# A change to a kernel

A Trainium2 kernel in raw Bass. Each change is traced through the code before it is run; then its result is given, and at the end why.

## The inputs

From the reference program:

~~~python
D_MODEL = 1024
BATCH = 1
SEQ = 512
DEPTH = 1
D_MIX = D_MODEL
GLA_WIDTH = D_MIX // 2
GLA_HEADS = 4
GLA_DV = GLA_WIDTH // GLA_HEADS
GLA_DK = GLA_DV // 2
GLA_KW = GLA_HEADS * GLA_DK
GLA_GATE_RANK = 16
GLA_TAU = 16.0
GLA_CHUNK = 64
ATT_WIDTH = D_MIX - GLA_WIDTH
ATT_HEADS = 8
ATT_HD = ATT_WIDTH // ATT_HEADS
ROT_DIM = ATT_HD // 4
ROPE_THETA = 500000.0
DILATED_PATTERNS = ((128, 1), (512, 4), (2048, 16))
ATT_BLOCK = 128
D_FF = 2816
EPS = 1e-6
IN_SIZES = (GLA_KW, GLA_KW, GLA_WIDTH, GLA_WIDTH, GLA_GATE_RANK, ATT_WIDTH, ATT_WIDTH, ATT_WIDTH)
D_IN = GLA_KW * 2 + GLA_WIDTH * 2 + GLA_GATE_RANK + ATT_WIDTH * 3
kernel_name = "hymba_gla_dilated_macaron_layer"
_drawn_inputs = setup_inputs
def setup_inputs(seed: int = 0) -> dict:
    key = jax.random.key(seed)
    ks = jax.random.split(key, 20)
    f32 = jnp.float32
    def nrm(k, shape, fan_in):
        return jax.random.normal(k, shape, f32) * (fan_in ** -0.5)
    def gain(k, shape):
        return 1.0 + 0.02 * jax.random.normal(k, shape, f32)
    x = jax.random.normal(ks[0], (BATCH, SEQ, D_MODEL), f32)
    positions = jnp.broadcast_to(jnp.arange(SEQ, dtype=jnp.int32)[None, :], (BATCH, SEQ))
    return {
        "x": x,
        "positions": positions,
        "ffn1_norm": gain(ks[1], (DEPTH, D_MODEL)),
        "ffn1_w1": nrm(ks[2], (DEPTH, D_MODEL, D_FF), D_MODEL),
        "ffn1_w3": nrm(ks[3], (DEPTH, D_MODEL, D_FF), D_MODEL),
        "ffn1_w2": nrm(ks[4], (DEPTH, D_FF, D_MODEL), D_FF),
        "mix_norm": gain(ks[5], (DEPTH, D_MODEL)),
        "w_in": nrm(ks[6], (DEPTH, D_MODEL, D_IN), D_MODEL),
        "gla_w_a2": nrm(ks[7], (DEPTH, GLA_GATE_RANK, GLA_KW), GLA_GATE_RANK),
        "gla_b_a": 0.01 * jax.random.normal(ks[8], (DEPTH, GLA_KW), f32),
        "gla_out_norm": gain(ks[9], (DEPTH, GLA_WIDTH)),
        "att_out_norm": gain(ks[10], (DEPTH, ATT_WIDTH)),
        "w_out": nrm(ks[11], (DEPTH, D_MIX, D_MODEL), D_MIX),
        "ffn2_norm": gain(ks[12], (DEPTH, D_MODEL)),
        "ffn2_w1": nrm(ks[13], (DEPTH, D_MODEL, D_FF), D_MODEL),
        "ffn2_w3": nrm(ks[14], (DEPTH, D_MODEL, D_FF), D_MODEL),
        "ffn2_w2": nrm(ks[15], (DEPTH, D_FF, D_MODEL), D_FF),
        "final_norm": gain(ks[16], (D_MODEL,)),
    }
def setup_inputs(seed=0):
    import zlib
    import numpy as np
    out = dict(_drawn_inputs(seed))
    spreads = {}
    factors = {'ffn1_norm': 4.655,
     'gla_b_a': 25.91,
     'gla_out_norm': 156.916,
     'att_out_norm': 87.273,
     'ffn2_norm': 25.359,
     'final_norm': 23.348}
    for name, (base, spread) in spreads.items():
        noise = np.random.default_rng([zlib.crc32(name.encode()), seed]).standard_normal(out[name].shape)
        drawn = base * np.exp(spread * noise) if base else spread * noise
        out[name] = __import__('jax').numpy.asarray(drawn.astype(out[name].dtype))
    for name, factor in factors.items():
        out[name] = (out[name] * factor).astype(out[name].dtype)
    return out
~~~

## The kernel

This version passes the check below. Parts that the changes do not touch are left out, as marked.

~~~python
import math
from contextlib import ExitStack
import numpy as np
import concourse.bass as bass
from concourse import mybir
F32 = mybir.dt.float32
F32R = mybir.dt.float32r
I32 = mybir.dt.int32
U32 = mybir.dt.uint32
ALU = mybir.AluOpType
ACT = mybir.ActivationFunctionType
P = 128
D = 1024
S = 512
KC = D // P
ST = S // P
# ... lines 17 to 19 left out
GLA_W, GLA_H, GLA_DV, GLA_DK, GLA_KW, GLA_RANK, CHUNK = 512, 4, 128, 64, 256, 16, 64
# ... lines 21 to 26 left out
T_GQ, T_GK, T_GR, T_AQ, T_AK, T_GA = 0, 2, 4, 8, 9, 16
UP_W, A_W, V_W = 2 * D, 2 * D, 4 * S
FFN_UNITS = FT + 2 * KC
FFN_TILES = 2 * FT + 2 * KC
MIX_UNITS = 4 + 2 + 2 + 4 + 4
# ... lines 32 to 37 left out
SEVEN = {(0, 0): (6, 7, 8, 9, 10, 11), (0, 12): tuple(range(10)), (2, 0): (5, 6, 7, 8, 9, 10, 11),
         (2, 12): tuple(range(10))}
TOKEN_SUMS = {0: {1: (0,), 2: (1,), 3: (2, 3)}, 2: {0: (0,), 1: (1,), 2: (2, 3)}}
PAIRS = KC // 2
QUAD = 4 * P
B22_AT, B21_AT, B11_AT, B12_AT = 0, QUAD, 2 * QUAD, 3 * QUAD
UP_AT = {(0, 0): B11_AT, (0, 1): B12_AT, (1, 0): B21_AT, (1, 1): B22_AT}
G_FFN1, G_MIX, G_FFN2, G_FINAL, G_GLA, G_ATT, G_BA = 0, 8, 16, 24, 32, 36, 40
N_GAINS = 42
C_ID, C_ONE, C_FREQ, C_SGN, C_EPS = 0, 128, 256, 257, 258
N_CONST = 259
M_STRIP, M_TRI, M_SCAN = 0, 512, 1024
N_MASKS = 1536
# ... lines 51 to 56 stand in the diff
MOVES_BEFORE = {2: range(0, 5), 3: range(5, 11), 4: range(11, MOVES)}
SHARED_FROM = 8
NORM = {0: 0, 2: 3}
GLA_BANKS = (0, 1, 4, 5)
ATT_BANKS = (6, 2, 3, 7)
TILE_STEPS = (0, 1, 2, 4, 5, 7)
HEAD_STEPS = (0, 0, 1, 1, 2, 3, 4, 4, 5, 6)
PART_STEPS = (7, 8, 10, 11, 12, 13, 13, 14)
MAGIC = 1.5 * 2.0 ** 23
TWO_PI = (6.28125, 0.00193500518798828125, 2 * math.pi - 6.28125 - 0.00193500518798828125)
SCORE_SCALE = HD ** -0.5
FAR = -1e30
def layer_program(nc, xw_dram, positions, gains_in, up1, down1, w_proj, w_ga, w_v, w_a2, w_o, up2, down2,
                  const_in, masks_in, final_gain, out):
    ctx = ExitStack()
    with ctx:
        def sb(name, shape, dt=F32, scope=ctx):
            return scope.enter_context(nc.sbuf_tensor(name, shape, dt))
        def sem(name):
            return ctx.enter_context(nc.semaphore(name))
        def ffn_hidden(n):
            scope = ExitStack()
            g_hi = sb(f"g_hi{n}", [P, PARTS[0][1], S], F32R, scope)
            g_lo = sb(f"g_lo{n}", [P, PARTS[0][1], S], F32R, scope)
            scope.close()
            return g_hi, g_lo
        hidden_mem = {1: ffn_hidden(1)}
        early = ExitStack()
        sb("under_early", [P, (2 * PARTS[0][1] - 4) * S], F32, early)
        pos_i = sb("pos_i", [P, S], I32, early)
        early.close()
        mix_low = ExitStack()
        projT = sb("projT", [P, 17, S], F32, mix_low)
        v_gla = sb("v_gla", [P, ST, GLA_W], F32, mix_low)
        gt = [[sb(f"gt{n}_{p}", [P, S], F32, mix_low) for p in range(2)] for n in range(1)]
        gt1_0 = sb("gt1_0", [P, S], F32, mix_low)
        mix_low.close()
        cat_low = ExitStack()
        sb("under_cat_lo", [P, T_GR, S], F32, cat_low)
        cat_lo = sb("cat_lo", [P, GLA_H, S], F32R, cat_low)
# ... lines 97 to 102 stand in the diff
        h_hi, h_lo = h_both[:, 0, :, :], h_both[:, 1, :, :]
        w_hi = [sb(f"w_hi{j}", [P, UP_W], F32R) for j in range(2)]
        w_lo = [sb(f"w_lo{j}", [P, UP_W], F32R) for j in range(2)]
        x = sb("x", [P, KC, S + 2 * P])
        raw = [sb(f"raw{j}", [P, UP_W]) for j in range(2)]
        const = sb("const", [P, N_CONST])
        masks = sb("masks", [P, N_MASKS])
        snap_gate = [masks[:, j * S:(j + 1) * S] for j in range(2)]
        snap_up = masks[:, 2 * S:3 * S]
        gains = sb("gains", [P, N_GAINS, 1])
        credit = sb("credit", [P, 1])
        wa2 = sb("wa2", [P, GLA_KW])
        rstd = sb("rstd", [P, S])
        rstd_tok = sb("rstd_tok", [P, ST])
        nrm = sb("nrm", [P, 3, ST])
# ... lines 118 to 125 left out
        def ffn_memory(n):
            scope = ExitStack()
            gate = sb(f"gate{n}", [P, S], F32, scope)
            prod = sb(f"prod{n}", [P, S], F32, scope)
            above = ExitStack()
            sums = sb(f"tok_sums{n}", [P, 2, 4, PAIRS, S // 2], F32R, above)
            above.close()
            if n == 2:
                token = (sb("x_tok", [P, ST, D], F32, scope),
                         sb("tok_sq", [P, 2 * ST], F32, scope), sb("tok_ms", [P, ST], F32, scope),
                         sb("x_blocks", [P, ST, D], F32, scope))
            scope.close()
            tok_sums[n] = sums
            return (*hidden_mem[n], gate, prod), token if n == 2 else None
        tok_sums = {}
        ffn_mem = {1: ffn_memory(1)[0]}
        mix = ExitStack()
        gt.append([gt1_0, sb("gt1_1", [P, S], F32, mix)])
        gt.append([sb(f"gt2_{p}", [P, S], F32, mix) for p in range(2)])
        negm = sb("negm", [P, 4 * ATT_H], F32, mix)
        den = sb("den", [P, 4 * ATT_H], F32, mix)
# ... lines 147 to 153 stand in the diff
        late = ExitStack()
        k_tok = sb("k_tok", [P, 2 * ST, P], F32, late)
        k_blocks = sb("k_blocks", [P, 2 * ST, P], F32, late)
        state = [sb(f"state{p}", [P, NCH, GLA_DV], F32, late) for p in range(2)]
        att_g = [sb(f"att_g{g}", [P, S], F32, late) for g in range(GLA_H)]
        raw_ga = sb("raw_ga", [P, KC, GA_COLS], F32, late)
        w_gate = sb("w_gate", [P, KC, GA_COLS], F32, late)
# ... lines 161 to 166 stand in the diff
        ffn_mem[2], (x_tok, tok_sq, tok_ms, x_blocks) = ffn_memory(2)
        ps = [ctx.enter_context(nc.psum_tensor(f"bank{b}", [P, S], F32)) for b in range(8)]
        xw_in = [sem(f"xw_in{j}") for j in range(KC - 1)]
        gains_in_sem = sem("gains_landed")
        const_landed = sem("const_landed")
        warm_zero = sem("warm_zero")
        pos_landed = sem("pos_landed")
        w_in = [sem(f"w_in{j}") for j in range(2)]
        first_round = sem("first_round")
        first_split = sem("first_split")
        first_sq = sem("first_sq")
        first_sum = sem("first_sum")
        masks_landed = sem("masks_landed")
# ... lines 180 to 215 left out
        rope_tab = sem("rope_tab")
        rope_scaled = sem("rope_scaled")
        rope_shuf = sem("rope_shuf")
        rope_cos = sem("rope_cos")
        rope_sin = sem("rope_sin")
        rope_done = sem("rope_done")
        z_done = sem("z_done")
        z_out = sem("z_out")
        act_step = sem("act_step")
        log_done = sem("log_done")
        gr_done = sem("gr_done")
        s_done = sem("s_done")
# ... lines 228 to 233 stand in the diff
        dve_step = sem("dve_step")
        b_done = sem("b_done")
        eb_done = sem("eb_done")
        tail_done = sem("tail_done")
        et_done = sem("et_done")
        gla_ready = sem("gla_ready")
        k_turned = sem("k_turned")
        k_moved = sem("k_moved")
        dve_scaled = sem("dve_scaled")
        act_scaled = sem("act_scaled")
        cat_round = sem("cat_round")
        cat_ready = sem("cat_ready")
# ... lines 246 to 287 left out
        U_MIX, U_FFN2 = FFN_UNITS, FFN_UNITS + MIX_UNITS
# ... lines 289 to 295 left out
        first_half = [u + sum(v < u for v in sevens) for u in range(N_UNITS)]
# ... lines 297 to 311 left out
        def in_tokens(layer, kind, a):
            return layer == 2 and kind == "down" and a > 0
        def ffn_phases(u0, t0):
            out = []
            for a, b in PARTS:
                out.append(("up", u0, t0, b - a, a))
                u0, t0 = u0 + b - a, t0 + 2 * (b - a)
                out.append(("down", u0, t0, KC, a))
                u0, t0 = u0 + KC, t0 + KC
            return out
        def hidden(phase):
            return next(b - a for a, b in PARTS if a == phase[4])
        def head_tiles(p):
            return (o_hi[:, p, :], o_lo[:, p, :]) if p < 2 else (h_hi[:, 4 + p, :], h_lo[:, 4 + p, :])
        def att_values(t, h):
            return x[:, 2 * t + h // 4, S + HD * (h % 4):S + HD * (h % 4 + 1)]
        def final_gains(lo, hi):
            return x[:, lo // (2 * P):hi // (2 * P), S:S + 2 * P]
        def quarters(tokens):
            return tokens.rearrange("p (a f) -> p a f", f=2 * P)
        def strips(s):
            out, at = [], 0
            for i in ATT_TILES[s % PER_PAIR]:
                out.append((i, slice(at, at + P * (i + 1))))
                at += P * (i + 1)
            return out
        def strip_width(s):
            return strips(s)[-1][1].stop
# ... lines 340 to 349 stand in the diff
            for base in (0, U_FFN2):
                if base <= u < base + FFN_UNITS:
                    for kind, u0, _, n, a in ffn_phases(base, 0):
                        if u0 <= u < u0 + n:
                            return UP_W if kind == "up" else P * next(b - c for c, b in PARTS if c == a)
            return UP_W
        @block.sync
        def _(sp):
            def load(u, i, src):
                if not (isinstance(i, int) and u + 2 * i < 2):
                    sp.wait_ge(w_split, split_count(u - 2) if isinstance(i, int) else first_half[u] - 1 + 2 * i)
                sp.dma_start(raw[u % 2][:, 0:src.shape[-1]], src).then_inc(w_in[u % 2], 16)
            def up_phase(u0, n, source):
                if u0 == 0:
                    for m in range(KC):
                        sp.dma_start(x[:, m, :], xw_dram[m]).then_inc(xw_in[m] if m < KC - 1 else w_in[0], 16)
                    load(1, 0, source(1))
                    sp.dma_start(const[:], const_in).then_inc(const_landed, 16)
                    sp.dma_start(wa2[:], w_a2).then_inc(const_landed, 16)
                    sp.dma_start(pos_i[:], positions.partition_broadcast(P)).then_inc(pos_landed, 16)
                for f in range(2 if u0 == 0 else 0, n):
                    load(u0 + f, 0, source(f))
            def phase(u0, n, source):
                with sp.Fori(0, n // 2) as i:
                    for j in range(2):
                        load(u0 + j, i, source(2 * i + j))
            def ffn(base, up, down):
                for kind, u0, _, n, a in ffn_phases(base, 0):
                    if kind == "up":
                        up_phase(u0, n, lambda f: up[f + a])
                    elif u0 == U_LAST:
                        for v in range(LAST_UNITS):
                            load(u0 + v, 0, down[1][v])
                            if v == 2:
                                sp.dma_start(x[:, 0:4, S:S + 2 * P], final_gain.rearrange("o (a f) -> (o a) f", f=2 * P)
                                             .partition_broadcast(P)).then_inc(gain_landed, 16)
                    else:
                        phase(u0, n, lambda m: down[0 if a == 0 else 1][m])
            ffn(0, up1, down1)
            sp.wait_ge(tile_out, BANK_CREDIT + FFN_TILES - KC)
            sp.dma_start(masks[:], masks_in).then_inc(masks_landed, 16)
# ... lines 391 to 398 stand in the diff
                cols = slice(half * S, half * S + S)
                sp.wait_ge(fin_done, n + 1)
                sp.dma_start(out[t][:, cols], x_tok[:, t, cols]).then_inc(stored, 16)
            sp.wait_ge(fin_last, 1)
            sp.dma_start(out[ST - 1][:, 0:HALF], x_tok[:, ST - 1, 0:HALF]).then_inc(stored, 16)
            sp.wait_ge(fin_done, 2 * ST - 1)
            sp.dma_start(out[ST - 1][:, S:S + HALF], x_tok[:, ST - 1, S:S + HALF]).then_inc(stored, 16)
            sp.wait_ge(stored, 16 * (2 * ST + 2))
        @block.gpsimd
        def _(pool):
            count = [0]
            def step(ins):
                count[0] += 1
                ins.then_inc(pool_step, 1)
                pool.wait_ge(pool_step, count[0])
# ... lines 414 to 432 left out
            for n in range(2 * ST):
                pool.wait_ge(rope_scaled, 2)
                pool.wait_ge(rope_shuf, n + 1)
                t = T_AQ + n
                nc.gpsimd.tensor_tensor(projT[:, t, :], projT[:, t, :], rope_c[:], ALU.mult).then_inc(rope_cos, 1)
        @block.scalar
        def _(act):
# ... lines 440 to 450 left out
            def round_sums(u, side):
                act.wait_ge(w_sums, 4 * sevens.index(u) + 4)
                hi = w_hi[(first_half[u] + side) % 2]
                at = QUAD if side else 2 * QUAD
                nc.scalar.activation(hi[:, at:at + 2 * QUAD].rearrange("p (a f) -> p a f", f=2 * P),
# ... lines 456 to 493 left out
            def ffn(layer, base, tbase, g_hi, gate, prod, next_gain):
                gb = FT * (layer // 2)
                sums, gain = tok_sums[1 + layer // 2], G_FFN2 if layer else G_FFN1
                def scale_pair(p):
# ... lines 498 to 500 left out
                    elif layer == 0:
# ... lines 502 to 510 left out
                for kind, u0, t0, n, a in ffn_phases(base, tbase):
# ... lines 512 to 536 left out
                    def up_phase():
                        made = TOKEN_SUMS[layer] if a == 0 else {}
                        for f in range(n + 1):
# ... lines 540 to 545 left out
                            elif u0 == 0 and f == 1:
# ... lines 547 to 590 left out
                    if in_tokens(layer, kind, a):
                        continue
                    if kind == "up":
# ... lines 594 to 626 left out
            U, T = U_MIX - 1, T_MIX
# ... lines 628 to 651 left out
            for n in range(4):
                act.wait_ge(tile_out, BANK_CREDIT + T + 9)
                nc.scalar.activation(projT[:, T_GR + n, :], projT[:, T_GR + n, :], ACT.Silu).then_inc(gr_done, 1)
# ... lines 655 to 665 left out
            def move_tile(n, w):
# ... lines 667 to 669 left out
                nc.scalar.activation(projT[:, T_AQ + 2 * n + w, :], ps[w][:], ACT.Copy).then_inc(tile_out, 1)
# ... lines 671 to 683 left out
            def exp_scores(s):
                for e in range(2):
                    act.wait_ge(s_masked, 2 * s + e + 1)
                    for i, cols in strips(s):
                        q = stat(s, i, e)
                        strip = probs[s % PROB_BUFS][e][:, cols]
# ... lines 690 to 695 left out
                    act.wait_ge(tile_done, tiles)
                    act.wait_ge(w_in[u % 2], 16 * (u // 2 + 1))
                nc.scalar.activation(w_hi[slot_of(u)][:, cols], raw[u % 2][:, cols],
                                     ACT.Copy).then_inc(quarter_round if q < 3 else w_round, 1)
            def scale_scalar(s):
                act.wait_ge(rden_done, s + 1)
                for e in range(2):
                    if on_scalar(s, e):
                        for i, cols in strips(s):
                            q = stat(s, i, e)
                            strip = probs[s % PROB_BUFS][e][:, cols]
                            ins = nc.scalar.activation(strip, strip, ACT.Copy, scale=rden[:, q:q + 1])
                        ins.then_inc(act_scaled, 1)
# ... lines 709 to 716 stand in the diff
            def high_concat(g):
                act.wait_ge(gla_scaled, g + 1)
                nc.scalar.activation(cat_hi[:, g, :], o_gla[g][:], ACT.Copy).then_inc(cat_round, 1)
            def high_heads(p):
                act.wait_ge(pv_done, PER_PAIR * (p + 1))
                nc.scalar.activation(sq_att[p], ps[6 + p % 2][:], ACT.Square).then_inc(att_squared, 1)
                nc.scalar.activation(head_tiles(p)[0], ps[6 + p % 2][:], ACT.Copy,
                                     scale=gains[:, G_ATT + p, :]).then_inc(att_round, 1)
            move_tile(0, 1)
            split_next(U + 9, 0, T + 19)
            for k in range(ATT_STEPS + 2):
                if k in TILE_STEPS:
                    tile = 2 + TILE_STEPS.index(k)
# ... lines 730 to 741 stand in the diff
                    split_next(U + 9 + n, 0, T + 19 + 2 * n)
                if 7 <= k < 11:
                    round_quarter(U + 14, k - 7, T + 25)
                if 1 <= k <= GLA_H:
                    high_concat(k - 1)
                if k in (7, 10, 12):
                    high_heads((7, 10, 12).index(k))
            nc.scalar.activation(credit[:], ones[:, 0:1], ACT.Ln)
            high_heads(3)
            act.wait_ge(att_sums_done, 1)
            nc.scalar.activation(rstd[:], ps[7][:], ACT.Ln, bias=const[:, C_EPS:C_EPS + 1],
                                 scale=1.0 / ATT_W).then_inc(att_ln, 1)
# ... lines 754 to 778 left out
            for t in range(ST):
# ... lines 780 to 790 left out
            act.wait_ge(tok_rstd, ST)
            act.wait_ge(tok_weighed, 1)
            for q in range(2):
                cols = slice(q * HALF, q * HALF + HALF)
                nc.scalar.activation(x_tok[:, ST - 1, cols], ffn_mem[2][3][:, cols], ACT.Copy,
                                     scale=nrm[:, 1, ST - 1:ST]).then_inc(fin_last, 1)
            act.wait_ge(fin_last, 2)
            act.dma_start(out[ST - 1][:, HALF:S], x_tok[:, ST - 1, HALF:S]).then_inc(stored, 16)
            act.wait_ge(fin_done, 2 * ST)
            act.dma_start(out[ST - 1][:, S + HALF:D], x_tok[:, ST - 1, S + HALF:D]).then_inc(stored, 16)
        @block.vector
        def _(dve):
# ... lines 803 to 808 left out
            def add_blocks(u):
                s, r = sevens.index(u), raw[u % 2]
                dve.wait_ge(w_in[u % 2], 16 * (u // 2 + 1))
                dve.wait_ge(sums_ready, PAIRS * (1 if u < U_MIX else 2))
# ... lines 813 to 822 left out
            def low_half(m):
# ... lines 824 to 837 left out
                at = QUAD if side else 2 * QUAD
                nc.vector.tensor_tensor(quads(lo[:, at:at + 2 * QUAD]), spare(4 * side, 4 * side + 4),
                                        quads(hi[:, at:at + 2 * QUAD]).bitcast(F32), ALU.subtract).then_inc(w_split, 1)
# ... lines 841 to 852 left out
            def low_h(count, m, col):
                dve.wait_ge(h_round, count + 1)
# ... lines 855 to 862 left out
            def mean_square(n, bank, width, out):
                dve.wait_ge(sums_done, n + 1)
                nc.vector.tensor_scalar(out, bank, 1.0 / width, EPS, ALU.mult, ALU.add).then_inc(sums_out, 1)
# ... lines 866 to 869 left out
            def ffn(layer, base, tbase, g_hi, g_lo, gate, prod, next_gain):
# ... lines 871 to 890 left out
                for kind, u0, t0, n, a in ffn_phases(base, tbase):
                    if in_tokens(layer, kind, a):
# ... lines 893 to 926 left out
                    def up_phase():
                        made = TOKEN_SUMS[layer] if a == 0 else {}
                        for f in range(n + 1):
# ... lines 930 to 932 left out
                            if f:
# ... lines 934 to 938 left out
                                else:
# ... lines 940 to 945 left out
                                    elif u0 + f - 1 != 1:
# ... lines 947 to 986 left out
                    if kind == "up":
                        if a == 0:
                            mean_square(NORM[layer], ps[6][:], D, rstd[:])
                            if layer:
                                mean_square(NORM[layer] + 1, ps[7][:, 0:ST], D, rstd_tok[:])
# ... lines 992 to 1030 left out
            mean_square(2, ps[7][:, 0:ST], D, rstd_tok[:])
            reciprocal_root(1, 1, rstd[:])
            reciprocal_root(2, 2, rstd_tok[:])
            U, T = U_MIX - 1, T_MIX
            def query_tile(w, t):
                dve.wait_ge(tile_done, t + 1)
                nc.vector.tensor_tensor(projT[:, T_GQ + w, :], ps[w][:], rstd[:], ALU.mult).then_inc(tile_out, 1)
            query_tile(0, T)
            dve.wait_ge(tile_done, T + 2)
            nc.vector.tensor_tensor(projT[:, T_GA, :], ps[4][:], rstd[:], ALU.mult).then_inc(tile_out, 1)
            def project(unit, tile, t):
                for w in range(2):
                    dve.wait_ge(tile_done, t + w + 1)
                    nc.vector.tensor_tensor(projT[:, tile + w, :], ps[2 * ((unit + 1) % 2) + w][:], rstd[:],
                                            ALU.mult).then_inc(tile_out, 1)
            def values_out(values, banks, t0):
                for t in range(ST):
# ... lines 1048 to 1050 left out
            def rotate(n):
                t = T_AQ + n
# ... lines 1053 to 1057 left out
                half = ROT // 2
                shuffled = (square, sumsq)[n % 2]
                nc.vector.stream_shuffle(shuffled[:], projT[:, t, :],
                                         [(c + half) % ROT if c < ROT else c for c in range(32)]).then_inc(rope_shuf, 1)
                dve.wait_ge(rope_shuf, n + 1)
                nc.vector.tensor_tensor(shuffled[:], shuffled[:], rope_s[:], ALU.mult).then_inc(rope_sin, 1)
            def rotated(n):
                t = T_AQ + n
                dve.wait_ge(rope_sin, n + 1)
                dve.wait_ge(rope_cos, n + 1)
                nc.vector.tensor_tensor(projT[:, t, :], projT[:, t, :], (square, sumsq)[n % 2][:],
                                        ALU.add).then_inc(rope_done, 1)
            def mask_scores(s):
# ... lines 1071 to 1077 stand in the diff
                            out=probs[s % PROB_BUFS][e][:, cols], in0=ps[4 + e][:, cols],
                            in1=masks[:, M_STRIP + S - P * (i + 1):M_STRIP + S], scale=-SCORE_SCALE, scalar=3e38,
                            op0=ALU.add, op1=ALU.min, accum_out=negm[:, q:q + 1])
                    ins.then_inc(s_masked, 1)
            def split_quarter(u, q):
                cols = slice(q * S, q * S + S)
                if q < 3:
                    dve.wait_ge(quarter_round, q + 1)
                else:
                    dve.wait_ge(w_round, first_half[u] + 1)
                ins = nc.vector.tensor_tensor(w_lo[slot_of(u)][:, cols], raw[u % 2][:, cols],
                                              w_hi[slot_of(u)][:, cols].bitcast(F32), ALU.subtract)
                if q == 3:
                    ins.then_inc(w_split, 1)
            def scale_probs(s):
                tiles = ATT_TILES[s % PER_PAIR]
                pair = slice(stat(s, tiles[0], 0), stat(s, tiles[-1], 1) + 1)
                dve.wait_ge(exp_done, 2 * s + 2)
                nc.vector.reciprocal(rden[:, pair], den[:, pair]).then_inc(rden_done, 1)
                dve.wait_ge(rden_done, s + 1)
                for e in range(2):
                    if not on_scalar(s, e):
                        for i, cols in strips(s):
                            q = stat(s, i, e)
# ... lines 1102 to 1107 stand in the diff
                nc.vector.scalar_tensor_tensor(low, ps[6 + p % 2][:], gains[:, G_ATT + p, :], high.bitcast(F32),
                                               ALU.mult, ALU.subtract).then_inc(att_ready, 1)
            def add_heads(p):
                dve.wait_ge(att_squared, p + 1)
                if p > 1:
                    dve.wait_ge(att_summed, p - 1)
                nc.vector.tensor_tensor(sq_att[0], sq_att[0], sq_att[p], ALU.add).then_inc(att_summed, 1)
            def gla_cumsum(p):
                dve.wait_ge(log_done, p + 1)
                chain(nc.vector.scalar_tensor_tensor(gt[0][p][:], gt[0][p][:], 0.0, gt[1][p][:], ALU.min, ALU.subtract))
                nc.vector.tensor_tensor_scan(gt[1][p][:], masks[:, M_SCAN:M_SCAN + S], gt[0][p][:], 0.0,
                                             ALU.mult, ALU.add).then_inc(b_done, 1)
            def gla_decay(p):
# ... lines 1121 to 1127 left out
            def gla_scale(p):
                dve.wait_ge(et_done, p + 1)
                nc.vector.tensor_tensor(gt[1][p][:], projT[:, T_GK + p, :], gt[1][p][:], ALU.mult).then_inc(gla_ready, 1)
                nc.vector.tensor_tensor(projT[:, T_GK + p, :], projT[:, T_GK + p, :], gt[2][p][:],
                                        ALU.mult).then_inc(gla_ready, 1)
                nc.vector.scalar_tensor_tensor(projT[:, T_GQ + p, :], projT[:, T_GQ + p, :], GLA_DK ** -0.5,
# ... lines 1134 to 1156 left out
            def gla_gated_output(g):
# ... lines 1158 to 1160 left out
                nc.vector.scalar_tensor_tensor(o, o, gains[:, G_GLA + g, :], projT[:, T_GR + g, :],
# ... lines 1162 to 1195 left out
            def token_norm(spare):
# ... lines 1197 to 1211 left out
                dve.wait_ge(tok_added, 2 * ST - 1)
                nc.vector.tensor_tensor(quarters(spare[:]), quarters(x_tok[:, ST - 1, 0:S]), final_gains(0, S),
# ... lines 1214 to 1243 left out
            for p in range(2):
                dve.wait_ge(gla_ready, 3 * p + 1)
                nc.vector.transpose(k_blocks[:, ST * p:ST * (p + 1), :],
# ... lines 1247 to 1257 left out
            for t in range(ST):
# ... lines 1259 to 1264 left out
            rotated(0)
            for g in range(2):
                gla_head_norm(g)
            rotate(1)
            gla_head_norm(2)
            rotated(1)
            gla_head_norm(3)
            gla_gated_output(0)
            split_next(U + 9, 0)
            for k in range(ATT_STEPS + 1):
                rotates = k in TILE_STEPS
                if k == 8:
# ... lines 1277 to 1282 stand in the diff
                    scale_probs(k - 1)
                if rotates:
                    rotate(2 + TILE_STEPS.index(k))
                if k < 3:
                    gla_gated_output(k + 1)
                if rotates and k < 5:
                    rotated(2 + TILE_STEPS.index(k))
                if 2 <= k < 2 + GLA_H:
                    g = k - 2
                    low_concat(g, cat_lo[:, g, :], o_gla[g][:], cat_hi[:, g, :])
                if k in (1, 4):
                    split_next(U + 10 + (1, 4).index(k), 0)
                if 8 <= k < 12:
# ... lines 1296 to 1346 left out
        def _(pe):
# ... lines 1348 to 1362 left out
            def token_sums():
                for t in range(ST):
# ... lines 1365 to 1367 left out
            def ffn(layer, base, tbase, g_hi, g_lo, gate, prod):
                gb, sums = FT * (layer // 2), tok_sums[1 + layer // 2]
                for kind, u0, t0, n, a in ffn_phases(base, tbase):
                    if in_tokens(layer, kind, a):
# ... lines 1372 to 1386 left out
                    def seven(f):
# ... lines 1388 to 1390 left out
                        def term(out, side, at, tokens, start=False):
                            hi, lo = w_hi[(m + side) % 2], w_lo[(m + side) % 2]
                            for p in range(PAIRS):
                                cols, both = slice(at + p * P, at + p * P + P), tokens(p)
                                nc.tensor.matmul(out, hi[:, cols], both[:, 0, :], start=start and p == 0, stop=False,
                                                 skip_group_check=True)
                                nc.tensor.matmul(out, hi[:, cols], both[:, 1, :], start=False, stop=False,
                                                 skip_group_check=True)
                                last = nc.tensor.matmul(out, lo[:, cols], both[:, 0, :], start=False, stop=p == PAIRS - 1,
# ... lines 1400 to 1421 left out
                    def first_unit():
                        def weights_ready(k, own, whole):
                            if k < KC - 1:
                                pe.wait_ge(own, k + 1)
                            else:
                                pe.wait_ge(whole, 1)
# ... lines 1428 to 1478 left out
                    if kind == "up":
# ... lines 1480 to 1492 left out
            for _ in range(WARM):
                nc.tensor.matmul(ps[7][:], rope_c[:, 0:P], rope_c[:], start=True, stop=True)
            ffn(0, 0, 0, *ffn_mem[1])
            pe.wait_ge(w_split, split_count(U_MIX))
            pe.wait_ge(tile_out, BANK_CREDIT + T_MIX - 1)
            tile_of(slot_of(U_MIX), 0, 0, wait=h_ready, base=8)
# ... lines 1499 to 1507 left out
            U, T = U_MIX - 1, T_MIX
            tile_of(slot_of(U_MIX), 1, 1)
# ... lines 1510 to 1514 left out
            def project_values(unit, half, banks, free):
                slot = slot_of(U + unit)
                pe.wait_ge(w_split, split_count(U + unit))
                for t in range(ST):
# ... lines 1519 to 1530 left out
            def gla_scores(p, banks):
                for c in range(NCH):
                    tok = slice(c * CHUNK, (c + 1) * CHUNK)
                    out = slice(CHUNK * (c % 2), CHUNK * (c % 2) + CHUNK)
                    for e in range(2):
                        r = GLA_DK * e
                        last = nc.tensor.matmul(ps[banks[e]][out, tok], projT[r:r + GLA_DK, T_GK + p, tok],
                                                projT[r:r + GLA_DK, T_GQ + p, tok], start=True, stop=True)
                        if c == NCH - 1:
                            last.then_inc(ag_done, 1)
            def gla_adds():
                pe.wait_ge(tile_out, BANK_CREDIT + T + 13)
                pe.wait_ge(k_moved, 16 * MOVES)
                for c in range(NCH - 1):
                    rows = slice(CHUNK * (c % 2), CHUNK * (c % 2) + CHUNK)
                    for p in range(2):
                        for hh in range(2):
                            g = 2 * p + hh
                            last = nc.tensor.matmul(
                                ps[4 + 2 * p + c % 2][hh * GLA_DK:(hh + 1) * GLA_DK, (c // 2) * P:(c // 2 + 1) * P],
                                k_tok[rows, ST * p + c // 2, hh * GLA_DK:(hh + 1) * GLA_DK],
                                v_gla[rows, c // 2, g * P:(g + 1) * P], start=True, stop=True)
                        last.then_inc(u_done, 1)
            def gla_within(p, turn):
                for t in range(ST):
                    for e in ((1, 0) if turn else (0, 1)):
# ... lines 1557 to 1564 left out
                        if turn and t == ST - 1:
                            last.then_inc(og_done, 1)
            def gla_across(p):
                for c in range(1, NCH):
                    tok = slice(c * CHUNK, (c + 1) * CHUNK)
                    for e in range(2):
                        r = GLA_DK * e
                        for side in range(2):
                            dv = slice(side * CHUNK, side * CHUNK + CHUNK)
                            last = nc.tensor.matmul(ps[4 + 2 * p + e][dv, tok], state[p][r:r + GLA_DK, c, dv],
                                                    projT[r:r + GLA_DK, T_GQ + p, tok],
# ... lines 1576 to 1591 left out
            for p in range(2):
                nc.tensor.matmul(ps[5 - p][:], wa2[:, p * P:(p + 1) * P], projT[:, T_GA, :],
# ... lines 1594 to 1636 left out
            def scores(s):
# ... lines 1638 to 1642 left out
                else:
                    pe.wait_ge(gla_half, 2)
                for i, cols in strips(s):
                    pieces = 2 if i else 1
                    width = P * (i + 1) // pieces
                    for c in range(pieces):
                        for e in range(2):
                            r = HD * e
                            last = nc.tensor.matmul(ps[4 + e][:, cols.start + c * width:cols.start + (c + 1) * width],
                                                    projT[r:r + HD, T_AQ + 2 * p, i * P:(i + 1) * P],
                                                    projT[r:r + HD, T_AK + 2 * p, c * width:(c + 1) * width],
                                                    start=True, stop=True)
                            if i == strips(s)[-1][0] and c == pieces - 1:
# ... lines 1656 to 1665 stand in the diff
                        last = nc.tensor.transpose(ps[2 + e][:, j * P:(j + 1) * P],
                                                   probs[s % PROB_BUFS][e][:, j * P:(j + 1) * P], ident)
                    last.then_inc(pt_done, 1)
            def weigh_values(s):
                p = s // PER_PAIR
                if s % PER_PAIR == 0:
                    if p >= 2:
                        pe.wait_ge(att_ready, p - 1)
# ... lines 1674 to 1686 stand in the diff
            def chunk(m, k, bank, hi, lo, first, last):
                w, slot = m % 2, slot_of(UO + m // 2)
                col = (w * KC + k) * P
                return product(ps[bank][:], w_hi[slot][:, col:col + P], w_lo[slot][:, col:col + P], hi, lo, first, last)
            def gla_part(m, half):
                if half == 0:
                    pe.wait_ge(w_split, split_count(UO + m // 2))
                    if m < 2:
                        pe.wait_ge(tile_out, BANK_CREDIT + T + 23 + m + 1)
                    elif m < 4:
                        pe.wait_ge(s_masked, 2 * ATT_STEPS + m - 3)
                    else:
                        pe.wait_ge(gla_part_out, m - 3)
# ... lines 1700 to 1710 left out
                        pe.wait_ge(att_ready, p + 1)
                    hi, lo = head_tiles(p)
                    ins = chunk(m, 4 + p, ATT_BANKS[m % 4], hi, lo, p == 0, p == 3)
                    if m == KC - 1 and p == 2:
                        ins.then_inc(h_free, 1)
                if pairs[-1] == 3:
                    ins.then_inc(tile_done, 1)
            for k in range(ATT_STEPS + 3):
                if k < ATT_STEPS:
                    scores(k)
                for h in range(len(HEAD_STEPS)):
                    if HEAD_STEPS[h] == k:
                        project_heads((h + 2) // 4 + 1, (h + 2) % 4 // 2, (h + 2) % 2)
# ... lines 1724 to 1733 stand in the diff
            heads_part(0, (3,))
# ... lines 1735 to 1741 stand in the diff
            heads_part(3, range(4))
            for m in range(4, KC):
                gla_part(m, 0)
                gla_part(m, 1)
                heads_part(m, range(4))
            ffn(2, U_FFN2, T_FFN2, *ffn_mem[2])
            g_hi, g_lo = ffn_mem[2][0:2]
            def last_product(t, half, k):
                tok, slot, col = slice(t * P, (t + 1) * P), slot_of(U_LAST + k // 2), k % 2 * D + half * S
                return product(last_bank(t, half)[:], g_hi[:, k, tok], g_lo[:, k, tok], w_hi[slot][:, col:col + S],
                               w_lo[slot][:, col:col + S], k == 0, k == LAST_KC - 1)
            pe.wait_ge(tile_out, BANK_CREDIT + T_LAST - 2 * LAST_KC)
            for k in range(LAST_KC - STAIR):
# ... lines 1755 to 1757 left out
                for t in range(ST):
# ... lines 1759 to 1771 left out
            for t in range(ST):
# ... lines 1773 to 1776 left out
def _constants():
# ... lines 1778 to 1782 left out
    seen = sum(((dist >= 0) & (dist % d == 0) & (dist // d <= w // d)).astype(np.float64) for w, d in PATTERNS)
# ... lines 1784 to 1786 left out
    masks[:, M_TRI:M_TRI + S] = np.tile(tri, (1, ST))
# ... lines 1788 to 1794 left out
def _blocks(w, width=P):
    k, n = w.shape
    return w.reshape(k // P, P, n // width, width).transpose(2, 1, 0, 3).reshape(n // width, P, k // P * width)
def kernel(x, positions, ffn1_norm, ffn1_w1, ffn1_w3, ffn1_w2, mix_norm, w_in, gla_w_a2, gla_b_a, gla_out_norm,
# ... lines 1799 to 1818 left out
    up2, (d2a, _) = ffn(ffn2_w1, ffn2_w3, ffn2_w2)
    d2b = np.asarray(ffn2_w2)[0][PARTS[1][0] * P:].reshape(LAST_UNITS, 2, P, D).transpose(0, 2, 1, 3)
    d2b = d2b.reshape(LAST_UNITS, P, 2 * D)
    arrays = {
# ... lines 1823 to 1827 left out
        "w_proj": pairs(np.concatenate([_blocks(w[:, c:c + n]) for c, n in
                                        [(GQ, GLA_KW), (GK, GLA_KW), (GR, GLA_W)] +
                                        [(c + P * n, P) for n in range(4) for c in (AQ, AK)]])),
        "w_ga": _blocks(np.pad(w[:, GA:GA + GLA_RANK], ((0, 0), (0, GA_COLS - GLA_RANK))), GA_COLS)[0],
        "w_v": np.concatenate([values(w[:, GV:GV + GLA_W]), values(w[:, AV:AV + ATT_W])]),
        "w_a2": np.tile(np.pad(np.asarray(gla_w_a2)[0], ((0, GA_COLS - GLA_RANK), (0, 0))), (P // GA_COLS, 1)),
        "w_o": pairs(_blocks(np.asarray(w_out)[0])),
# ... lines 1835 to 1840 left out
    ap = {k: nc.dram_tensor("in_" + k, v.shape, mybir.dt.from_np(v.dtype), kind="ExternalInput").ap() for k, v in arrays.items()}
    out = nc.dram_tensor("out", (ST, P, D), F32, kind="ExternalOutput").ap()
    layer_program(nc, ap["xw"], ap["positions"], ap["gains"], ap["up1"], (ap["down1a"], ap["down1b"]), ap["w_proj"],
                  ap["w_ga"], ap["w_v"], ap["w_a2"], ap["w_o"], ap["up2"], (ap["down2a"], ap["down2b"]),
# ... lines 1845 to 1847 left out
~~~

## The check

Each version is built for the chip and then run in the instruction-level simulator with its race detector on. The run must end, and the outputs must be finite and agree with the reference within bounds. A version can fail by a data race, a semaphore race, a deadlock, NaN or inf, wrong values, a read of memory that it has not written, or a refusal by the build. The simulator fills memory that was never written with NaN and refuses most reads of bytes that still belong to an earlier tile. The race detector takes semaphore waits and drains, with what follows from them, as order. Queue order serves between TensorE's matmuls and transposes, except in the row-tile case below; on another engine it does not order a compute instruction's write after an earlier compute instruction's read, whatever the distance. It also counts as data races, when nothing orders them, two engines on one PSUM bank and 32-partition quadrant, reads included; two matmuls from different row tiles of one tiling mode into one bank and quadrant; and two Pool instructions in which different Q7 cores both read or both write the same 16 partitions, the cores being counted from each operand's start partition. A wait on an engine's compute instruction covers its earlier compute instructions. Most reads of SBUF or PSUM bytes last written under another tensor's name are refused, padding included.

## Change 1, to the kernel above

~~~diff
--- before.py
+++ after.py
@@ -51,6 +51,7 @@
 ATT_TILES = ((0, 1), (2,), (3,))
 PER_PAIR = len(ATT_TILES)
 ATT_STEPS = PER_PAIR * ATT_H // 2
+TURNED = range(4, 11)
 HALF = S // 2
 PROB_BUFS = 3
 MOVES = 16
@@ -97,6 +98,10 @@
         sb("over_cat_lo", [P, 17 - T_GR - GLA_H, S], F32, cat_low)
         cat_hi = sb("cat_hi", [P, GLA_H, S], F32R, cat_low)
         cat_low.close()
+        turn_low = ExitStack()
+        sb("under_turn", [P, 17 + GLA_W * ST // S, S], F32, turn_low)
+        turn_blocks = [sb("turn_blocks0", [P, 2 * S], F32, turn_low)]
+        turn_low.close()
         hidden_mem[2] = ffn_hidden(2)
         sb("hidden", [P, 2 * PARTS[0][1] * S])
         h_both = sb("h_both", [P, 2, KC, S], F32R)
@@ -147,7 +152,8 @@
         rden = sb("rden", [P, 4 * ATT_H], F32, mix)
         late = ExitStack()
         probs = [[sb(f"probs{j}_{e}", [P, S], F32, late) for e in range(2)] for j in range(PROB_BUFS)]
-        probsT = [[sb(f"probsT{j}_{e}", [P, S], F32, late) for e in range(2)] for j in range(2)]
+        turned = [sb(f"probsT{j}", [P, 2 * S], F32, late) for j in range(2)]
+        probsT = [[both[:, e * S:(e + 1) * S] for e in range(2)] for both in turned]
         o_hi = sb("o_hi", [P, 2, S], F32R, late)
         o_lo = sb("o_lo", [P, 2, S], F32R, late)
         late.close()
@@ -161,6 +167,8 @@
         late.close()
         mix.close()
         sq_att = [projT[:, T_GQ + p, :] for p in range(4)]
+        turn_blocks.append(projT[:, T_AQ:T_AQ + 2, :].rearrange("p n f -> p (n f)"))
+        turn_dram = [nc.dram_tensor(f"turn_dram{j}", (P, 2 * S), F32, kind="Internal").ap() for j in range(2)]
         out_part = [projT[:, T_AQ + j, :] for j in range(2)]
         o_gla = [gt[1][0], gt[1][1], gt[2][0], gt[2][1]]
         sq_gla = [projT[:, T_GK, :], projT[:, T_GK + 1, :], gt[0][0][:], gt[0][1][:]]
@@ -228,6 +236,9 @@
         s_masked = sem("s_masked")
         exp_done = sem("exp_done")
         rden_done = sem("rden_done")
+        turn_ready = sem("turn_ready")
+        turn_written = sem("turn_written")
+        turn_landed = sem("turn_landed")
         pt_done = sem("pt_done")
         pt_out = sem("pt_out")
         pv_done = sem("pv_done")
@@ -340,10 +351,16 @@
         def stat(s, i, e):
             return 2 * (ST * (s // PER_PAIR) + i) + e
         def on_scalar(s, e):
+            if s in TURNED:
+                return True
             return s % 2 == 1 if s < SHARED_FROM else e == 1
         def scaled_count(s, e):
             mine = on_scalar(s, e)
             return sum(on_scalar(r, f) == mine for r in range(s + 1) for f in range(2) if (r, f) <= (s, e))
+        def pe_turns(s):
+            return 2 * sum(r not in TURNED for r in range(s))
+        def blocks_of(s):
+            return strip_width(s) // P
         def unit_size(u):
             if u >= U_LAST:
                 return UP_W
@@ -391,8 +408,25 @@
             sp.dma_start(raw_ga[:].rearrange("p k c -> p (k c)"), w_ga).then_inc(ga_in, 16)
             phase(U_MIX, 4, lambda n: w_proj[n])
             phase(U_MIX + 4, 4, lambda n: w_v[n])
-            phase(U_MIX + 8, 4, lambda n: w_proj[n + 4])
-            phase(U_MIX + 12, 4, lambda n: w_o[n])
+            for n in range(4):
+                load(U_MIX + 8 + n, 0, w_proj[n + 4])
+            for n in range(3):
+                load(U_MIX + 12 + n, 0, w_o[n])
+            for s in TURNED:
+                n = s - TURNED[0]
+                width = 2 * blocks_of(s) * 32
+                sp.wait_ge(turn_ready, 2 * n + 2)
+                if n >= 2:
+                    sp.wait_ge(turn_landed, 64 * (n - 1))
+                sp.dma_start(turn_dram[n % 2][:, 0:4 * width], turn_blocks[n % 2][:, 0:4 * width]).then_inc(turn_written, 16)
+                sp.wait_ge(turn_written, 16 * (n + 1))
+                sp.wait_ge(pv_done, s - 1)
+                for a in range(4):
+                    sp.dma_start(turned[s % 2][:, a * width:(a + 1) * width],
+                                 turn_dram[n % 2][32 * a:32 * a + 32, 0:4 * width].rearrange("r (b f) -> b r f", b=4)
+                                 ).then_inc(turn_landed, 16)
+                if s == 9:
+                    load(U_MIX + 15, 0, w_o[3])
             ffn(U_FFN2, up2, down2)
             for n in range(2 * ST - 2):
                 t, half = n // 2, n % 2
@@ -709,8 +743,7 @@
             def move_probsT(s):
                 width = strip_width(s)
                 for e in range(2):
-                    q = 2 * s + e
-                    act.wait_ge(pt_done, q + 1)
+                    act.wait_ge(pt_done, pe_turns(s) + e + 1)
                     if s >= 2:
                         act.wait_ge(pv_done, s - 1)
                     nc.scalar.activation(probsT[s % 2][e][:, 0:width], ps[2 + e][:, 0:width], ACT.Copy).then_inc(pt_out, 1)
@@ -730,12 +763,11 @@
                     move_tile(tile // 2, tile % 2)
                 if k == 8:
                     scale_scalar(k - 1)
-                    move_probsT(k - 2)
                 if k < ATT_STEPS:
                     exp_scores(k)
                 if 1 <= k <= ATT_STEPS and k != 8 and on_scalar(k - 1, 1):
                     scale_scalar(k - 1)
-                if k >= 2 and k != 8:
+                if k >= 2 and k - 2 not in TURNED:
                     move_probsT(k - 2)
                 if k in (1, 4):
                     n = (1, 4).index(k) + 1
@@ -1071,7 +1103,11 @@
                 for e in range(2):
                     dve.wait_ge(s_done, 2 * s + e + 1)
                     if s >= PROB_BUFS:
-                        dve.wait_ge(pt_done, 2 * (s - PROB_BUFS) + e + 1)
+                        old = s - PROB_BUFS
+                        if old in TURNED:
+                            dve.wait_ge(turn_ready, 2 * (old - TURNED[0]) + e + 1)
+                        else:
+                            dve.wait_ge(pt_done, pe_turns(old) + e + 1)
                     for i, cols in strips(s):
                         q = stat(s, i, e)
                         ins = nc.vector.tensor_tensor_reduce(
@@ -1102,6 +1138,16 @@
                             strip = probs[s % PROB_BUFS][e][:, cols]
                             ins = nc.vector.tensor_scalar(strip, strip, rden[:, q:q + 1], None, ALU.mult)
                         ins.then_inc(dve_scaled, 1)
+            def turn_probs(s):
+                n, width = s - TURNED[0], strip_width(s)
+                for e in range(2):
+                    dve.wait_ge(act_scaled, scaled_count(s, e))
+                    if n >= 2:
+                        dve.wait_ge(turn_written, 16 * (n - 1))
+                    at = turn_blocks[n % 2][:, 0:2 * width].rearrange("p (b n f) -> p n b f", b=4, f=32)
+                    nc.vector.transpose(at[:, e * blocks_of(s):(e + 1) * blocks_of(s), :, :],
+                                        probs[s % PROB_BUFS][e][:, 0:width].rearrange("p (n b f) -> p n b f", b=4, f=32)
+                                        ).then_inc(turn_ready, 1)
             def low_heads(p):
                 dve.wait_ge(att_round, p + 1)
                 high, low = head_tiles(p)
@@ -1277,6 +1323,8 @@
                     scale_probs(k - 1)
                 if k < ATT_STEPS:
                     mask_scores(k)
+                if k - 2 in TURNED:
+                    turn_probs(k - 2)
                 if k in (6, 8):
                     rotated(k - 1 if k == 8 else 6)
                 if k and k != 8:
@@ -1656,10 +1704,9 @@
                                 last.then_inc(s_done, 1)
             def transpose_probs(s):
                 for e in range(2):
-                    q = 2 * s + e
                     pe.wait_ge(act_scaled if on_scalar(s, e) else dve_scaled, scaled_count(s, e))
                     if s:
-                        pe.wait_ge(pt_out, q - 1)
+                        pe.wait_ge(pt_out, pe_turns(s) + e - 1)
                     else:
                         pe.wait_ge(tile_out, BANK_CREDIT + T + 17)
                     for j in range(strip_width(s) // P):
@@ -1674,13 +1721,22 @@
                         pe.wait_ge(att_squared, p - 1)
                     else:
                         pe.wait_ge(gla_half, 4)
-                pe.wait_ge(pt_out, 2 * s + 2)
+                if s in TURNED:
+                    pe.wait_ge(turn_landed, 64 * (s - TURNED[0] + 1))
+                else:
+                    pe.wait_ge(pt_out, pe_turns(s) + 2)
+                def turned_block(e, at):
+                    if s not in TURNED:
+                        return probsT[s % 2][e][:, at:at + P]
+                    count = blocks_of(s)
+                    whole = turned[s % 2][:, 0:2 * count * P].rearrange("p (a n f) -> p a n f", a=4, f=32)
+                    return whole[:, :, e * count + at // P, :]
                 for i, cols in strips(s):
                     for j in range(i + 1):
                         for e in range(2):
                             h, at = 2 * p + e, cols.start + j * P
                             last = nc.tensor.matmul(ps[6 + p % 2][HD * e:HD * (e + 1), i * P:(i + 1) * P],
-                                                    att_values(j, h), probsT[s % 2][e][:, at:at + P],
+                                                    att_values(j, h), turned_block(e, at),
                                                     start=j == 0, stop=j == i, skip_group_check=True)
                 last.then_inc(pv_done, 1)
             UO, TO = U + 13, T + 25
@@ -1724,10 +1780,14 @@
                 for h in range(len(PART_STEPS)):
                     if PART_STEPS[h] == k:
                         gla_part(h // 2, h % 2)
-                if 2 <= k < ATT_STEPS + 2:
+                if 2 <= k < ATT_STEPS + 2 and k - 2 not in TURNED:
                     transpose_probs(k - 2)
-                if k >= 3:
+                if k >= 3 and k - 3 not in TURNED:
+                    if k - 4 in TURNED:
+                        weigh_values(k - 4)
                     weigh_values(k - 3)
+                elif k >= 4 and k - 4 in TURNED:
+                    weigh_values(k - 4)
             pe.wait_ge(att_squared, 3)
             pe.wait_ge(att_ready, 3)
             heads_part(0, (0, 1, 2))
@@ -1735,7 +1795,7 @@
             pe.wait_ge(att_squared, 4)
             pe.wait_ge(att_summed, 3)
             nc.tensor.matmul(ps[7][:], ones, sq_att[0], start=True, stop=True).then_inc(att_sums_done, 1)
-            pe.wait_ge(pt_out, 2 * ATT_STEPS)
+            pe.wait_ge(pt_out, pe_turns(ATT_STEPS))
             heads_part(1, range(4))
             heads_part(2, range(4))
             pe.wait_ge(att_ln, 1)
~~~

### Trace

1. Hunks in order.
- `TURNED = range(4, 11)`: seven steps, n = 0..6.
- `turn_blocks0`: SBUF, 2·S columns laid at offset 21·S in the low memory.
- `turned[j]` becomes one [P, 2·S] tensor for each former pair; `probsT` are its halves. The size is unchanged.
- `turn_blocks[1]` is a view of projT tiles T_AQ and T_AQ+1 (8, 9); `turn_dram` is two internal DRAM tensors.
- New semaphores are `turn_ready`, `turn_written`, `turn_landed`.
- `on_scalar`, `pe_turns`, `blocks_of`: counts change.
- SP: static loads for the last eight mix units, then the turn loop, with the last load inside it after s = 9.
- ACT: `move_probsT` only for steps outside TURNED, with renumbered `pt_done`.
- DVE: `mask_scores` waits change; `turn_probs(k-2)` is added.
- PE: `transpose_probs` skips TURNED, `weigh_values` reads `turned_block` one step later, and the final `pt_out` wait changes.

2. Does the layout give the transpose? Strip widths are 384, 384, 512, so `blocks_of` is 3, 3, 4. For s=4, `at` is 768 columns viewed as b=4, n=6, f=32. VectorE transposes 32×32 blocks, so partition 32a+r, column (b,n,f) holds query 32a+f and key 32b+r of block n. The landing for `a` reads DRAM rows 32a..32a+31 as `b r f` and fills `turned` partitions 32b+r, columns a·192 onward. `whole` is (a, n, f), so `whole[:, :, e*3+j, :]` is key partition by 128 queries in order. The values are right. The DRAM view carries the partition movement, while the SBUF side steps only dim 0, as the DMA page of the Trainium skill demands.

3. Are the operands legal? The transpose is fp32 SBUF to SBUF with three free dims; the moving operand is [P, 4, 32], 128 columns. The landing pairs a [128, width] destination with a [4, 32, width] source of equal element count. The builder's shape test is not printed, so a refusal stays possible but unshown.

4. Who owns the bytes? projT is 17·S and v_gla 4·S, so offset 21·S is gt0_0 and gt0_1. The view is written under `turn_blocks0` in 768 or 1024 columns, and SP reads `0:4*width`, with 4·192=768 or 4·256=1024: exactly what was written. `sq_gla[2]` and `[3]` use gt0 only for the head norms, which DVE runs before the loop; turn_probs(4) is at k=6. cat_hi ends at 21·S, so it does not overlap. Tiles 8 and 9 were last scored by steps 0 to 2; turn_probs(5), at k=7, follows waits on later `s_done`. The first write of `out_part` over tiles 8 and 9 is in left-out lines, so that reuse is undecided.

5. Counts. For s=11, `pe_turns(11)` is 8 and `pt_out` waits are 7 and 8, met by steps 0..3. ACT waits `pt_done` 9 and 10. The last wait is `pe_turns(12)`=10. `scaled_count` and ACT agree: TURNED steps scale both e on ACT, and `scale_scalar(k-1)` runs for each. `mask_scores(7)` waits turn_ready 2 from `turn_probs(4)`, issued at k=6, one trip earlier. These close.

6. Does the schedule deadlock? PE at k=7 weighs nothing, at k=8 weighs 4, at k=13 weighs 9, at k=14 weighs 10 and 11, so every step is weighed once. `high_heads(1)` at ACT k=10 needs `pv_done` 6, from weigh(5) at PE k=9, whose turn DVE makes at k=7. `high_heads(2)` at k=12 needs weigh(8) at PE k=12, turned at DVE k=10. `load(U_MIX + 15, ...)` waits the split of U+14, whose fourth quarter follows in DVE's `8 <= k < 12` trips, none of which needs turn 10. The printed lines show no cycle.

7. `turned` reuse: landing s waits `pv_done` s-1, so weigh(s-2), the last reader of that half, is finished. ACT's move of 11 waits `pv_done` 10, which covers weigh(9). Closed.

8. `turn_written`: SP issues one DMA and at once waits `16 * (n + 1)`, so no two increments are in flight together. DVE's `16 * (n - 1)` covers the read of turn n-2 exactly. Closed.

9. `turn_landed`: can increments of two turns be mixed? Each turn issues four DMAs, 64 in all, on this one semaphore. PE for s=4 does `pe.wait_ge(turn_landed, 64 * (s - TURNED[0] + 1))`, that is 64, before weigh(4).
What must SP pass before issuing turn 1 (s=5)? It passes `turn_ready` 4, from DVE at k=7; no `turn_landed` wait, since n=1; `turn_written` 32; and `pv_done` 4, which is weigh(3), done at PE k=6. None is a wait on `turn_landed`. To the detector turn 1's increments can therefore be mixed with turn 0's, and PE's 64 can be met by, say, 40 from turn 0 and 24 from turn 1.

10. Could a longer chain order them? DVE's turn_probs(5) depends on `act_scaled` and on scores up to 7, and PE issues scores(7) and scores(8) before weigh(4). `turn_written` concerns the other leg. No wait on turn 0's landing sits in that chain. The queue alone does not help either: the Trainium skill, on DMA, says completion is not FIFO per issuing engine, and that two DMAs in flight on one semaphore can pass a count before the first has fully landed; it calls for one semaphore per in-flight slot.

11. A middle trip: for s=6, n=2, SP waits `64 * (n - 1)` = 64, its first wait on `turn_landed`, with turns 0 and 1 both issued. The same count is meant to protect `turn_dram[0]` from being rewritten while turn 0 reads it. At s=8, n=4, the wait is 192 for turns 0..2 with turn 3 already issued; turn 3's gate was `pv_done` 6, weigh(5), which covers turn 1 only, and `turn_landed` 128, also turn 1. The ambiguity repeats on later trips; at n=6 the wait is 320 with up to 384 issued.

12. Elsewhere the printed code keeps per-slot counts, such as `w_in[u % 2]` gated by `w_split`, or waits for a total as with `stored`. `turn_landed` has neither form.

13. Weighing. The layout, counts and buffer reuse close. The fault met first is PE's wait for 64 on `turn_landed`, which to the detector increments from turn 1 can help satisfy; no wait on `turn_landed` excludes it, whatever the timing of a given run. A shape refusal at the landing DMA or the moving operand is the lesser possibility. The forecast is a semaphore race on `turn_landed`.

Verdict before the run: it fails with a semaphore race (chance of passing: 17 in 100).

### Result

The version failed with a semaphore race.

~~~text
SemaphoreRace: SP (I-241) increments semaphore 171:turn_landed from 64 to 80 and is not ordered after PE (I-7342)'s wait for it >= 64, which can be met by SP (I-233) (incremented it to 16), SP (I-234) (incremented it to 32), SP (I-235) (incremented it to 48), SP (I-236) (incremented it to 64) and also by SP (I-234) (incremented it to 32), SP (I-235) (incremented it to 48), SP (I-236) (incremented it to 64) and this update: on hardware the wait may pass after either.
~~~

## Trying a fix

Step 9 found it. SP's I-233 to I-236 are turn 0's landings, which take `turn_landed` to 64; I-241 is turn 1's first, and nothing orders it after PE I-7342's wait for 64. Step 11's wait on SP shares the slip. One count per `turned` half is needed, where `pv_done` already orders reuse.

~~~diff
--- before.py
+++ after.py
@@ -239,5 +239,5 @@
         turn_ready = sem("turn_ready")
         turn_written = sem("turn_written")
-        turn_landed = sem("turn_landed")
+        turn_landed = [sem(f"turn_landed{j}") for j in range(2)]
         pt_done = sem("pt_done")
         pt_out = sem("pt_out")
@@ -418,5 +418,5 @@
                 sp.wait_ge(turn_ready, 2 * n + 2)
                 if n >= 2:
-                    sp.wait_ge(turn_landed, 64 * (n - 1))
+                    sp.wait_ge(turn_landed[n % 2], 64 * (n // 2))
                 sp.dma_start(turn_dram[n % 2][:, 0:4 * width], turn_blocks[n % 2][:, 0:4 * width]).then_inc(turn_written, 16)
                 sp.wait_ge(turn_written, 16 * (n + 1))
@@ -425,5 +425,5 @@
                     sp.dma_start(turned[s % 2][:, a * width:(a + 1) * width],
                                  turn_dram[n % 2][32 * a:32 * a + 32, 0:4 * width].rearrange("r (b f) -> b r f", b=4)
-                                 ).then_inc(turn_landed, 16)
+                                 ).then_inc(turn_landed[n % 2], 16)
                 if s == 9:
                     load(U_MIX + 15, 0, w_o[3])
@@ -1723,5 +1723,5 @@
                         pe.wait_ge(gla_half, 4)
                 if s in TURNED:
-                    pe.wait_ge(turn_landed, 64 * (s - TURNED[0] + 1))
+                    pe.wait_ge(turn_landed[(s - TURNED[0]) % 2], 64 * ((s - TURNED[0]) // 2 + 1))
                 else:
                     pe.wait_ge(pt_out, pe_turns(s) + 2)
~~~

Turn n + 2 is the next to raise the same semaphore. SP issues its landings only after `pv_done` s + 1, which follows PE's wait for turn n, and after its own wait for 64 * (n // 2 + 1). Both waits are then unambiguous, and the last counts are 256 and 192. One semaphore more should fit. A fault hidden so far is the main risk: `out_part` over projT tiles 8 and 9, or an order in left-out lines that the later weighing upsets. Chance of passing: 70 in 100.

The patched version passed the check.

The run confirms the split: no threshold can now be met early by a later turn's landings, though it was not run on a chip. The patch cures the fault; it adds no wait. The SP and PE waits were not tested apart. The forecast's worry about `out_part` and left-out lines was a guess, and the run showed no such fault. No printed line needs the same mend.

## Why change 1 failed

The Trainium skill, on DMA, gives the rule: two DMAs in flight on one semaphore can fill each other's count, so each in-flight slot needs its own. Before the change ACT filled `probsT` itself and raised `pt_out` once per copy; one engine's compute instructions complete in order, so a total named which copies were done. Whether PE on a chip could read partly landed values in `turned` is not shown. That was not run.

The trace in hindsight. Step 9 decided it: it listed what SP passes before s=5 and found no wait on `turn_landed`.

Step 11 holds at s=8: neither `pv_done` 6 nor turn 3's own `turn_landed` wait for `64 * (3 - 1)` covers turn 2's increments.

The first run reached the simulator, which settles step 3's doubt about a refusal of the shapes. The pass bears out step 2's layout and steps 5 to 8. Step 4 left the reuse of tiles 8 and 9 by `out_part` undecided; the patched version keeps that reuse and passes.

To carry over. When a change issues DMAs in rounds on one semaphore, check that the next round's DMAs are ordered after each wait for the previous total, or after the increments that this total counts; otherwise use one semaphore per in-flight slot, and check the same order where a slot is used again.
